# A change to a kernel

A Trainium2 kernel in raw Bass. Each change is traced through the code before it is run; then its result is given, and at the end why.

## The inputs

From the reference program:

~~~python
D_MODEL = 1024
BATCH = 1
SEQ = 256
DEPTH = 1
GRID_W = 64
CTX_LEN = 256
N_MOD = 6
EPS = 1e-6
F_GROUPS = 8
F_GROUP_DIM = 128
F_WIDTH = F_GROUPS * F_GROUP_DIM
D_INNER = 2 * D_MODEL
HEAD_DIM = 64
N_HEADS = D_INNER // HEAD_DIM
N_GROUPS = 4
HEADS_PER_GROUP = N_HEADS // N_GROUPS
D_STATE = 128
BC_WIDTH = N_GROUPS * D_STATE
CONV_K = 5
CHUNK = 128
N_EXPERTS = 32
TOP_K = 4
D_FF = D_MODEL
SWIGLU_LIMIT = 7.0
SWIGLU_ALPHA = 1.702
MOE_BLOCK = 128
OFF_X = 0
OFF_BF = OFF_X + D_INNER
OFF_BB = OFF_BF + BC_WIDTH
OFF_DT = OFF_BB + BC_WIDTH
OFF_CF = OFF_DT + 2 * N_HEADS
OFF_CB = OFF_CF + BC_WIDTH
OFF_Z = OFF_CB + BC_WIDTH
OFF_F = OFF_Z + D_INNER
OFF_GF = OFF_F + F_WIDTH
OFF_GS = OFF_GF + D_MODEL
IN_COLS = OFF_GS + D_MODEL
XB_CH = OFF_DT
CONV_CH = XB_CH + 2 * BC_WIDTH
DEPTH_2 = 2
GROUP = D_MODEL // N_GROUPS
CHUNK_2 = 64
HGRN_HEADS = 4
GLA_HEADS = 4
GLA_KEY = GROUP // (2 * GLA_HEADS)
GLA_GATE_RANK = 16
GLA_GATE_NORM = 16.0
RWKV_HEADS = 4
RWKV_DECAY_RANK = 64
def setup_inputs(seed=0):
    out = dict(first_inputs(seed))
    for name, value in second_inputs(seed + 1).items():
        if name != "x":
            out[name + "_2"] = value
    return out
def setup_inputs(seed=0):
    import zlib
    import numpy as np
    out = dict(_drawn_inputs(seed))
    spreads = {}
    factors = {'ctx': 2.69,
     'c_ctx': 2.869,
     'conv_b': 4.05,
     'ssd_norm_w': 2.67,
     'b_router': 3.187,
     'b_gate_up': 8.0,
     'b_down': 6.454,
     'ln1_g_2': 2.701,
     'ln2_g_2': 3.417,
     'ln2_b_2': 3.505,
     'hgrn_lb_logits_2': 5.695,
     'hgrn_norm_g_2': 22.452,
     'gla_gate_b_2': 7.056,
     'gla_norm_g_2': 23.291,
     'rwkv_w2_2': 7.322,
     'rwkv_a0_2': 6.337,
     'rwkv_k_k_2': 26.453,
     'rwkv_k_a_2': 7.441,
     'rwkv_r_k_2': 5.085,
     'rwkv_lnx_g_2': 22.822,
     'rwkv_lnx_b_2': 31.46,
     'rwkv_v0_2': 8.0,
     'rwkv_v1_2': 3.509,
     'rwkv_v2_2': 3.426}
    for name, (base, spread) in spreads.items():
        noise = np.random.default_rng([zlib.crc32(name.encode()), seed]).standard_normal(out[name].shape)
        drawn = base * np.exp(spread * noise) if base else spread * noise
        out[name] = jnp.asarray(drawn.astype(out[name].dtype))
    for name, factor in factors.items():
        out[name] = (out[name] * factor).astype(out[name].dtype)
    return out
~~~

## The kernel

This version passes the check below. Parts that the changes do not touch are left out, as marked.

~~~python
import concourse.bass as bass
from concourse import mybir
from contextlib import ExitStack
import numpy as np
F32 = mybir.dt.float32
ALU = mybir.AluOpType
ACT = mybir.ActivationFunctionType
D = 1024
KT = D // 128
N = 256
NHEAD = 32
D_IN = 2048
# ... lines 13 to 18 left out
TILES2 = ([(c, 128) for c in range(0, 1536, 128)] + [(1536, 16), (1552, 128), (1680, 128)]
          + [(1808 + 128 * i, 128) for i in range(8)] + [(2832, 32)] + [(2864 + 128 * i, 128) for i in range(8)])
CHUNKS2 = [(20, 24), (16, 20), (12, 16), (0, 4), (8, 12), (4, 8), (24, 28), (28, 32)]
# ... lines 22 to 29 stand in the diff
    _at += _k
assert _at == 8 * len(ORDER2)
VECS = [("b_mod", 48), ("norm1_w", 8), ("norm2_w", 8), ("conv_w", 160), ("conv_b", 32),
# ... lines 33 to 41 left out
def constants():
# ... lines 43 to 48 left out
    one = [("ident", r == c), ("TU", r <= c), ("SL", r > c), ("TL", r >= c), ("SU", r < c), ("ones", r >= 0 * c),
           ("head", (r // 64 == c // 64) / 64.0), ("dft", np.concatenate([cs[:128], cs[128:]], 1)),
           ("dfc", np.cos(tf) * s), ("dfs", np.sin(tf) * s), ("iota", 0 * r + c),
           ("rows2", r % 32 == np.arange(2)[None, :]), ("eps", 0 * r + np.array([[1e-6, 1e-5, 64e-5]]))]
# ... lines 53 to 55 left out
    same = (r // 64) == (c // 64)
    su, iu = same & (r < c), same & (r <= c)
    lev = [((c // n) % 2 == 1) & (r // n == c // n - 1) for n in (1, 2, 4, 8, 16, 32)]
# ... lines 59 to 65 left out
    two = [("ret", np.concatenate(dec, 1)), ("rwm", np.concatenate([su, iu, su, iu], 1)),
           ("lev", np.concatenate(lev, 1)), ("keep", np.broadcast_to(i2[None, :] % 64 != 0, (128, 256))), ("rot", rot),
           ("inv", np.tile(inv, 4)[:, None]), ("alpha", (r == c) * ALPHA)]
    out = []
    for part in (one, two):
        at, where, cols = 0, {}, []
# ... lines 72 to 78 left out
def vector_rows(a):
    def rows(ap):
        names = " ".join("abc"[:len(ap.shape)])
        flat = ap.rearrange(f"{names} -> ({names})") if len(ap.shape) > 1 else ap
        return flat.rearrange("(r w) -> r w", w=128)
    out = []
    def add(at, ap, lo=0):
# ... lines 86 to 97 left out
        elif name in ("hgrn_norm_g_2", "gla_norm_g_2"):
# ... lines 99 to 115 left out
        self.n, self.i, self.per, self.at = 0, None, 0, 0
    def enter(self, i, per):
        self.i, self.per, self.at = i, per, self.n
# ... lines 119 to 124 left out
def build(nc, a, out, where1, where2):
    ctx = ExitStack()
    with ctx:
# ... lines 128 to 130 left out
        def S(name):
            if name not in sems:
                sems[name] = ctx.enter_context(nc.semaphore(name))
            return sems[name]
        P = [ctx.enter_context(nc.psum_tensor(f"P{i}", [128, 512], F32)) for i in range(8)]
# ... lines 136 to 143 left out
        def k1(n):
            at, w = where1[n]
            return C1[:, at:at + w]
        def reg(at, *dims):
            v = R[:, at:at + int(np.prod(dims))]
            if len(dims) == 2:
                v = v.rearrange("p (a b) -> p a b", a=dims[0])
            if len(dims) == 3:
                v = v.rearrange("p (a b c) -> p a b c", a=dims[0], b=dims[1])
            return v
# ... lines 154 to 159 left out
        H = reg(24576, 2, 4, 512)
# ... lines 161 to 194 left out
        B0 = SPB
# ... lines 196 to 255 left out
        PT = reg(2048, 32, N)
        mixT = reg(10240, KT, N)
        C2 = reg(12288, a["const2"].shape[1])
        def k2(n):
            at, w = where2[n]
            return C2[:, at:at + w]
        fT = PT[:, 2:4, :]
        lg2 = PT[:, 12, :]
        qT = reg(5888, 3, N)
# ... lines 265 to 279 stand in the diff
        Bt = reg(B0 + 2560, 2, N)
        Kt = reg(B0 + 3072, 2, N)
# ... lines 282 to 285 left out
        LM = reg(B0 + 5632, 8, 512)
# ... lines 287 to 291 left out
        XI = reg(B0 + 11776, 8, 128)
# ... lines 293 to 296 left out
        gr = reg(B0 + 15360, 2, N)
# ... lines 298 to 354 left out
        jobs = [("xin", 8), ("ss1", 1), ("tab", (NTAB + 3) // 4), ("xb", 32), ("dt", 1), ("seg", 4), ("z", 8),
                ("ytr", 8), ("gs", 8), ("u", 4), ("ff1", 8), ("ff2", 4), ("gf", 8), ("four", 8), ("wo", 8),
# ... lines 357 to 363 stand in the diff
                jobs += [("rt1", 2), ("ht1", 4), ("rkn1", 1), ("xm", 8)]
            jobs += [(f"lbA{l}", 1), (f"lbB{l}", 1)]
        jobs += [("fin", 8)]
        START, at = {}, 0
        for name, k in jobs:
# ... lines 369 to 375 stand in the diff
            return ap[0][bass.ds(e, 1)].rearrange("a b c -> (a b) c")
        def a_units(e):
# ... lines 378 to 384 left out
        def dense_halves(e):
            off = 128 * FFE
            cols = slice(off * e, off * (e + 1))
            us = []
# ... lines 389 to 394 left out
        STEPS = ["ang_ready", "rw_shift", "wa_ready", "kk_sq", "v_shift", "cum", "cum_prev", "vm", "abk_ready", "rkr_ready",
                 "inv_end", "o_ready", "o_sq", "hsq", "qk_ready", "rc_sq", "mix_ready"]
# ... lines 397 to 400 left out
        def mixed(name, l):
            return len(STEPS) * l + STEPS.index(name) + 1
        LEVELS = 6
        SPANS = (0, 1, 2, 4, 8, 16, 32, 64, 128)
        def halves(x, n):
# ... lines 406 to 413 stand in the diff
        flags = st[:, 8:10].bitcast(mybir.dt.int32)
        def sweeps(eng, run, i):
# ... lines 416 to 578 left out
        def _(pe):
            cu, tick, ffc = Count(), Count(), Count()
            ident = k1("ident")
            def mm(out, lhsT, rhs, start=True, stop=True):
                return nc.tensor.matmul(out, lhsT, rhs, start=start, stop=stop, skip_group_check=True)
            def turn(out, in_):
                return nc.tensor.transpose(out, in_, ident[0:in_.shape[0], 0:in_.shape[0]])
# ... lines 586 to 595 left out
            def job(stage, i):
                n = START[stage] + i
                assert n == tick.n, (stage, i, n, tick.n)
                tick.n += 1
                if i == 0 and n:
                    pe.wait_ge(S("mm_free"), n)
                elif stage in PAIRED:
                    pe.wait_ge(S("mm_free"), n - 1)
                elif n >= 4:
                    pe.wait_ge(S("mm_free"), n - 3)
                return psum(stage, n)
# ... lines 607 to 611 left out
            def done(last):
                last.then_inc(S("mm_done"), 1)
# ... lines 614 to 616 left out
            def empty_all():
                pe.wait_ge(S("mm_free"), tick.n)
# ... lines 619 to 631 left out
            def total(stage, i, lhsT, srcs):
                b = job(stage, i)
                for k, s in enumerate(srcs):
                    last = mm(b[:, 0:s.shape[1]], lhsT, s, k == 0, k == len(srcs) - 1)
                done(last)
# ... lines 637 to 736 left out
            def decays(i, nx):
                d, step, c, g = SSD[i]
                tk = slice(128 * (c - 2), 128 * (c - 2) + 128)
                pe.wait_ge(S("A1_ready"), nx + 1)
                if nx:
                    pe.wait_ge(S("CB_ready"), nx)
                    pe.wait_ge(S("EX_ready"), nx)
                mm(P[4][:, 0:128], Bf[:, 4 * d + g, tk], Cf[:, 4 * d + g, tk])
                for h in range(8):
                    last = mm(P[5 + h // 4][:, 128 * (h % 4):128 * (h % 4) + 128], A1[:, 128 * h:128 * h + 128],
                              k1("TL" if d else "TU"))
                last.then_inc(S("seg_done"), 1)
            for i, (d, step, c, g) in enumerate(SSD):
                if step >= 2:
                    tk = slice(128 * (c - 2), 128 * (c - 2) + 128)
# ... lines 752 to 756 left out
                    mm(P[0][:, :], Cf[:, 4 * d + g, tk], H[:, d, g, :]).then_inc(S("yo_done"), 1)
# ... lines 758 to 1063 left out
            def project(l, name):
                for q in range(*FILL[name]):
                    j, k = q // KT, q % KT
                    i, (c0, w) = ORDER2[j], chunk2(l, j // 4)
                    t0, tw = TILES2[i]
                    if k == 0:
                        if j % 4 == 0:
                            held[0] = unit()
                        if l or j >= 2:
                            pe.wait_ge(S("p_free"), 32 * l + j - 1)
                    if j == 0:
                        pe.wait_ge(S("x_ready"), KT * 2 * l + k + 1)
                    if k == 2 and j % 4 == 0 and j:
                        pe.wait_ge(S("p_done"), 32 * l + j)
                        pe.sem_inc(S("unit_used"), 1)
                    last = mm(P[j % 2][0:tw, 0:N], wproj(held[0], w, k, t0 - c0, t0 - c0 + tw), xT[:, k, :], k == 0, k == KT - 1)
                    if k == KT - 1:
                        last.then_inc(S("p_done"), 1)
                    if q == 8 * 32 - 1:
                        pe.wait_ge(S("p_done"), 32 * (l + 1))
                        pe.sem_inc(S("unit_used"), 1)
            def flat(x):
                return x.rearrange("p a b -> p (a b)")
            for l in range(2):
# ... lines 1088 to 1105 left out
                pe.wait_ge(S("vector_step"), mixed("kk_sq", l))
                total(f"kkn{l}", 0, k1("head"), [flat(kks)])
                project(l, "vmA")
                if l:
                    pe.wait_ge(S("vector_step"), mixed("v_shift", l))
# ... lines 1111 to 1121 left out
                pe.wait_ge(S("vector_step"), mixed("abk_ready", l))
# ... lines 1123 to 1130 left out
                for i in range(8):
                    b = job(f"lm{l}", i)
                    h, q = i // 2, i % 2
                    hp, t, tk = slice(64 * (h % 2), 64 * (h % 2) + 64), h // 2, slice(128 * q, 128 * q + 128)
# ... lines 1135 to 1139 left out
                pe.wait_ge(S("vector_step"), mixed("rkr_ready", l))
# ... lines 1141 to 1159 left out
                pe.wait_ge(S("vector_step"), mixed("inv_end", l))
                for c in range(4):
                    q, o = c // 2, slice(64 * (c % 2), 64 * (c % 2) + 64)
                    tk, n = slice(64 * c, 64 * c + 64), 4 * l + c
                    pe.wait_ge(S("S_ready"), 5 * l + c + 1)
                    fresh = True
                    for r in range(2):
                        for h in range(4):
                            hp, t, hv = slice(64 * (h % 2), 64 * (h % 2) + 64), h // 2, slice(64 * h, 64 * h + 64)
# ... lines 1169 to 1180 left out
                    for h in range(4):
                        hv = slice(64 * h, 64 * h + 64)
# ... lines 1183 to 1187 left out
                    for r in range(2):
                        for h in range(4):
                            hp, t, hv = slice(64 * (h % 2), 64 * (h % 2) + 64), h // 2, slice(64 * h, 64 * h + 64)
# ... lines 1191 to 1195 left out
                            for z, (row, lhsT, rhs) in enumerate(three):
                                if row == r:
                                    last = mm(P[6][hp, 256 * t + 64 * c:256 * t + 64 * c + 64], lhsT, rhs,
                                              h % 2 in fresh, z == 2)
                                    fresh -= {h % 2}
                            if c % 2 == r:
                                mm(P[7][hp, 64 * t:64 * t + 64], tok[o, 0, q, hv], Ut[o, hv], t == 0, False)
                                last = mm(P[7][hp, 64 * t:64 * t + 64], tok[o, 1, q, hv], tok[o, 2, q, hv], False, True)
                        if not r:
# ... lines 1205 to 1254 stand in the diff
                if not l:
                    pe.wait_ge(S("consts2"), 32)
                for i in range(2):
                    total(f"rot{l}", i, k2("rot"), [flat(PT[:, 24 + 2 * i:26 + 2 * i, :])])
                b = job(f"rv{l}", 0)
                for c in range(2):
                    for t in range(2):
                        last = turn(b[:, 256 * c + 128 * t:256 * c + 128 * t + 128], PT[:, 28 + t, 128 * c:128 * c + 128])
                done(last)
                pe.wait_ge(S("vector_step"), mixed("qk_ready", l))
                for i in range(8):
                    h, q = i // 2, i % 2
                    hp, t = slice(64 * (h % 2), 64 * (h % 2) + 64), h // 2
# ... lines 1268 to 1270 left out
                for h in range(4):
                    hp, hv = slice(64 * (h % 2), 64 * (h % 2) + 64), slice(64 * h, 64 * h + 64)
# ... lines 1273 to 1277 left out
                pe.wait_ge(S("vector_step"), mixed("rc_sq", l))
                total(f"rnB{l}", 0, k1("head"), [flat(rq)])
                pe.wait_ge(S("vector_step"), mixed("mix_ready", l))
# ... lines 1281 to 1313 left out
            def mark(ins, name):
                c = counts.setdefault(name, Count())
                c.n += 1
                ins.then_inc(S(name), 1)
                eng.wait_ge(S(name), c.value(c.n))
# ... lines 1319 to 1323 left out
        def _(dve):
# ... lines 1325 to 1327 left out
            def V(ins):
                mark(ins, "dve")
            def F(n, ins):
                ins.then_inc(S("mm_free"), 1)
                dve.wait_ge(S("mm_free"), n + 1)
            def ready(stage, i=0):
                n = START[stage] + i
                dve.wait_ge(S("mm_done"), n + 1)
                return n, psum(stage, n)
            def tt(out, a_, b_, op=ALU.mult):
                return v.tensor_tensor(out=out, in0=a_, in1=b_, op=op)
            def ts(out, in_, s1, s2, op0=ALU.mult, op1=ALU.add):
                return v.tensor_scalar(out, in_, s1, s2, op0, op1)
            def stt(out, in0, s, in1, op0=ALU.mult, op1=ALU.mult):
                return v.scalar_tensor_tensor(out=out, in0=in0, scalar=s, in1=in1, op0=op0, op1=op1)
            def flat(x):
                return x.rearrange("p a b -> p (a b)")
# ... lines 1345 to 1347 left out
            def over(k, x):
                return x.unsqueeze(1).to_broadcast([128, k, x.shape[1]])
# ... lines 1350 to 1433 left out
            for d, step, c, g in SSD:
                hs = slice(32 * d + 8 * g, 32 * d + 8 * g + 8)
# ... lines 1436 to 1448 left out
                if step < 3:
# ... lines 1450 to 1452 left out
                    else:
                        hv = H[:, d, g, :].rearrange("p (h e) -> p h e", h=8)
# ... lines 1455 to 1523 left out
                    V(v.tensor_tensor_scan(pre, k1("ones")[:, 0:ne], eq, 0.0, ALU.mult, ALU.add))
# ... lines 1525 to 1544 left out
                V(v.tensor_tensor_scan(start, k1("ones")[:, 0:ne], cnt, 0.0, ALU.mult, ALU.add))
# ... lines 1546 to 1580 left out
            def a_sweep(p):
# ... lines 1582 to 1584 left out
                def gate64(x, n):
# ... lines 1586 to 1588 left out
                    ts(gl64, gl64, 7.0, None, ALU.min, ALU.bypass).then_inc(S("a_gl64"), 1)
                def gate32(x, n):
# ... lines 1591 to 1594 left out
                    ts(g, g, 7.0, None, ALU.min, ALU.bypass).then_inc(S("a_gl32"), 1)
# ... lines 1596 to 1721 left out
            for l in range(2):
# ... lines 1723 to 1747 left out
                dve.wait_ge(S("p_free"), 32 * l + 4)
# ... lines 1749 to 1753 left out
                for i in range(3):
                    n, b = ready(f"lr{l}", i)
                    if i < 2:
                        bias = col(("rwkv_w0_2", "rwkv_a0_2")[i], 2 * l, 2).unsqueeze(2).to_broadcast([128, 2, N])
# ... lines 1758 to 1762 left out
                dve.wait_ge(S("p_free"), 32 * l + 7)
# ... lines 1764 to 1766 left out
                dve.wait_ge(S("p_free"), 32 * l + 8)
# ... lines 1768 to 1785 left out
                    mark(v.tensor_copy(vfk, PT[:, 19:21, :]), "vector_step")
# ... lines 1787 to 1799 left out
                dve.wait_ge(S("p_free"), 32 * l + 12)
# ... lines 1801 to 1815 left out
                dve.wait_ge(S("mm_free"), START[f"tk{l}"] + 3)
                for lev in range(LEVELS + 1):
                    m = 2 * (LEVELS * l + lev)
                    for s_ in range(2):
# ... lines 1820 to 1824 left out
                        if lev < LEVELS:
                            if lev:
                                dve.wait_ge(S("inv_y"), m + s_ - 1)
                            x_ = tt(XI[:, four, :], LM[:, four, 0:128], over(4, k2("lev")[:, 128 * lev:128 * lev + 128]))
# ... lines 1829 to 1846 left out
                for c in range(4):
                    dve.wait_ge(S("SO_done"), 4 * l + c + 1)
# ... lines 1849 to 1852 left out
                    if c == 0:
                        n, b = ready(f"gate{l}")
                        F(n, ts(ga_, b[:, 0:N], col("gla_gate_b_2", l), None, ALU.add, ALU.bypass))
                        mark(stt(gb_, ga_, -1.0, ga_, ALU.mult, ALU.max), "abs")
                        dve.wait_ge(S("scalar_step"), scalar("hsig", l))
                        V(tt(qT[:, 0:2, :], qT[:, 0:2, :], PT[:, 0:2, :]))
                        if l:
                            V(ts(lbc[:, 2:4], lbc[:, 0:2], -1.0, 1.0))
                            for t in range(2):
                                V(ts(fT[:, t, :], fT[:, t, :], lbc[:, 2 + t:3 + t], lbc[:, t:t + 1]))
# ... lines 1863 to 1869 stand in the diff
                        dve.wait_ge(S("ln"), l + 2)
                        V(stt(ga_, ga_, 0.0, gb_, ALU.min, ALU.subtract))
                        V(ts(lg2, ga_, 1.0 / 16, None, ALU.mult, ALU.bypass))
# ... lines 1873 to 1955 stand in the diff
                V(ts(cosT, cosT, -2.0, 1.0))
                V(tt(qk, PT[:, 24:28, :], over(4, cosT)))
                for i in range(2):
                    n, b = ready(f"rot{l}", i)
                    F(n, tt(rsw[:, 2 * i:2 * i + 2, :], b[:, :].rearrange("p (t n) -> p t n", t=2), over(2, sinT)))
                mark(tt(qk, qk, rsw, ALU.add), "vector_step")
                rooted()
                dve.wait_ge(S("scalar_step"), scalar("hg_sig", l))
                V(tt(hg[:, 0:2, :], hg[:, 0:2, :], PT[:, 6:8, :]))
# ... lines 1965 to 1975 left out
                for h in range(4):
                    n, b = ready(f"ro{l}", h)
                    hp = slice(64 * (h % 2), 64 * (h % 2) + 64)
# ... lines 1979 to 2007 left out
        def _(act_):
            mark, note = marker(act_)
            roots = [0]
            def fn(out, in_, f, **kw):
                return nc.scalar.activation(out, in_, f, **kw)
            def A(ins):
                mark(ins, "act")
            def F(n, ins):
                ins.then_inc(S("mm_free"), 1)
                act_.wait_ge(S("mm_free"), n + 1)
            def ready(stage, i=0):
                n = START[stage] + i
                act_.wait_ge(S("mm_done"), n + 1)
                return n, psum(stage, n)
            def eps(i):
                return k1("eps")[:, i:i + 1]
            def inverse_root(x):
                mark(fn(x, x, ACT.Exp, scale=-0.5), "rooted")
# ... lines 2026 to 2036 left out
            def flat(x):
                return x.rearrange("p a b -> p (a b)")
# ... lines 2039 to 2049 left out
            for at, lo, src in a["vec_dmas"]:
                r = at % 128
                act_.dma_start(vload[r:r + src.shape[0], at // 128, lo:lo + src.shape[1]], src).then_inc(S("vecs"), 16)
            for dst, src in ((dtb[:, :], a["dt_bias"]), (av, a["a_log"])):
                act_.dma_start(dst, src.rearrange("a b c -> a (b c)").to_broadcast([128, 64])).then_inc(S("rows"), 16)
            act_.dma_start(dskip, a["d_skip"].to_broadcast([128, 32])).then_inc(S("rows"), 16)
# ... lines 2056 to 2135 left out
            def a_sweep(p):
                def gate(x, n):
                    act_.wait_ge(S("a_gl64"), x.at(1, n + 1))
                    fn(sg64, gl64, ACT.Sigmoid, scale=1.702).then_inc(S("a_sg64"), 1)
                def gate_low(x, n):
                    act_.wait_ge(S("a_g32"), x.at(1, n + 1))
                    wait(act_, "a_act32", x.at(1, n))
                    fn(gl32[0:64, :], P[1][64:128, :], ACT.Copy).then_inc(S("a_shg"), 1)
                def gate_sig(x, n):
                    act_.wait_ge(S("a_gl32"), x.at(1, n + 1))
                    fn(sg32[0:64, :], gl32[0:64, :], ACT.Sigmoid, scale=1.702).then_inc(S("a_sg32"), 1)
# ... lines 2147 to 2154 left out
                for x in visits(act_, p):
                    act_.wait_ge(S("a_u32"), x.at(1, 1))
                    fn(ul32[0:64, :], P[3][64:128, :], ACT.Copy).then_inc(S("a_shu"), 1)
                    act_.wait_ge(S("a_t32"), x.at(1, 1))
                    fn(aT32, P[5][:, 0:256], ACT.Copy).then_inc(S("a_t32c"), 1)
# ... lines 2160 to 2165 left out
                    fn(ys32[0:64, :], P[7][64:128, :], ACT.Copy).then_inc(S("a_shy"), 1)
# ... lines 2167 to 2213 left out
            def project(l, upto):
                while held[0] < 32 * l + upto:
                    j = held[0] % 32
                    w = TILES2[ORDER2[j]][1]
                    act_.wait_ge(S("p_done"), held[0] + 1)
                    fn(PT[0:w, ORDER2[j], :], P[j % 2][0:w, 0:N], ACT.Copy).then_inc(S("p_free"), 1)
                    held[0] += 1
                    act_.wait_ge(S("p_free"), held[0])
            def tiles(name):
                return FILL[name][1] // KT
            for l in range(2):
# ... lines 2225 to 2228 left out
                act_.wait_ge(S("vector_step"), mixed("rw_shift", l))
# ... lines 2230 to 2233 left out
                act_.wait_ge(S("vector_step"), mixed("wa_ready", l))
# ... lines 2235 to 2237 left out
                act_.wait_ge(S("mm_free"), START[f"kkn{l}"] + 1)
                A(fn(flat(t3), flat(t3), ACT.Ln))
                inverse_root(flat(t3))
                project(l, tiles("vmB"))
                act_.wait_ge(S("vector_step"), mixed("cum", l))
                A(fn(cl, tn, ACT.Exp))
                mark(fn(Bt, tn, ACT.Exp, scale=-1.0), "scalar_step")
                act_.wait_ge(S("vector_step"), mixed("cum_prev", l))
                mark(fn(tm, kks, ACT.Exp), "scalar_step")
                project(l, 12)
                if l:
                    act_.wait_ge(S("vector_step"), mixed("vm", l))
# ... lines 2250 to 2253 left out
                        project(l, tiles("tk"))
# ... lines 2255 to 2259 left out
                for lev in range(LEVELS):
                    for s_ in range(2):
                        act_.wait_ge(S("inv_y"), 2 * (LEVELS * l + lev) + s_ + 1)
# ... lines 2263 to 2265 left out
                for c in range(4):
# ... lines 2267 to 2273 left out
                    if c == 0:
                        A(fn(qT[:, 0:2, :], PT[:, 0:2, :], ACT.Sigmoid))
                        mark(fn(fT, fT, ACT.Sigmoid), "scalar_step")
                    elif c == 1:
                        act_.wait_ge(S("abs"), l + 2)
                        mark(fn(cum[:, 1, :], cum[:, 1, :], ACT.Exp, scale=-1.0), "exp_neg")
                    elif c == 2:
                        act_.wait_ge(S("one_more"), l + 2)
                        mark(fn(cum[:, 1, :], cum[:, 1, :], ACT.Ln), "ln")
# ... lines 2283 to 2302 stand in the diff
                    log_of(f"hn{l}", i, flat(hr4)[:, 512 * i:512 * i + 512], 2 * N, 1.0, 0)
                inverse_root(flat(hr4))
                act_.wait_ge(S("vector_step"), mixed("qk_ready", l))
                mark(fn(rsw[:, 0:2, :], PT[:, 30:32, :], ACT.Sigmoid), "scalar_step")
                log_of(f"rnB{l}", 0, flat(ang[:, 0:2, :]), 2 * N, 1.0, 1)
                inverse_root(flat(ang[:, 0:2, :]))
# ... lines 2309 to 2319 left out
        def _(pool):
            mark, note = marker(pool)
            g_ = nc.gpsimd
            def Gm(ins):
                mark(ins, "pool")
            def tt(out, a_, b_, op=ALU.mult):
                return g_.tensor_tensor(out=out, in0=a_, in1=b_, op=op)
            def over(k, x):
                return x.unsqueeze(1).to_broadcast([128, k, x.shape[1]])
# ... lines 2329 to 2336 left out
            def steps(i, nx):
                d, step, c, g = SSD[i]
                hs = slice(32 * d + 8 * g, 32 * d + 8 * g + 8)
# ... lines 2340 to 2343 left out
            for i, (d, step, c, g) in enumerate(SSD):
                hs = slice(32 * d + 8 * g, 32 * d + 8 * g + 8)
# ... lines 2346 to 2363 left out
            pool.dma_start(rb, a["b_router"].to_broadcast([128, NEXP])).then_inc(S("router"), 16)
# ... lines 2365 to 2376 left out
            def a_sweep(p):
                def offset(e):
                    return pool.value_load(offs[0:1, bass.ds(e + 32 * p, 1)], min_val=0, max_val=NEXP * 32)
                def turn(value):
                    wait(pool, "a_pool", value)
                    pool.sem_inc(S("a_pool"), 1)
                def spread(x, w, c0):
                    big, low = bias64[w], bias32[w]
                    for i, (out_, row, count) in enumerate(((big, 32, 128), (low, 32, 64), (big, 0, 64), (low, 0, 32))):
                        turn(x.at(18, 2 * (c0 + i)))
                        g_.partition_broadcast(out_[0:count, :], brow[64 * w + row:64 * w + row + 1, :], channels=count)                            .then_inc(S("a_pool"), 1)
                def columns(x, n, before):
                    off = offset(x.expert(n))
                    turn(before)
                    g_.tensor_copy(XG2[:, (x.s + n) % 2], XS[:, :, bass.ds(off, CAP0)]).then_inc(S("a_pool"), 1)
# ... lines 2392 to 2428 left out
            def m_sweep(p):
                def offset(e):
                    return pool.value_load(offs[0:1, bass.ds(e + 32 * p, 1)], min_val=0, max_val=2 * N)
                def columns(x, n):
                    off = offset(x.expert(n))
                    g_.tensor_copy(XG2[:, (x.s + n) % 2], XSm[:, :, bass.ds(off, CAP0)]).then_inc(S("m_xg"), 1)
# ... lines 2435 to 2475 left out
            pool.dma_start(posi, a["positions_2"].to_broadcast([128, N])).then_inc(S("consts2"), 16)
            small_weights(0)
            for l in range(2):
# ... lines 2479 to 2487 stand in the diff
                else:
                    pool.dma_start(wr[:, :, 0:8], a["moe_router_2"][0].rearrange("(k p) e -> p k e", p=128))\
                        .then_inc(S("router"), 16)
                if l:
                    mark(g_.iota(iota1[:, 0:512], [[1, 512]], base=1, channel_multiplier=0, allow_small_or_imprecise_dtypes=True),
                         "pool_set")
                    pool.wait_ge(S("mm_free"), START["ht1"] + 4)
                    mark(g_.memset(XSm[:, :, 2 * N:MROWS], 0.0), "pool_set")
# ... lines 2496 to 2515 left out
~~~

## The check

Each version is built for the chip and then run in the instruction-level simulator with its race detector on. The run must end, and the outputs must be finite and agree with the reference within bounds. A version can fail by a data race, a semaphore race, a deadlock, NaN or inf, wrong values, a read of memory that it has not written, or a refusal by the build. The simulator fills memory that was never written with NaN and refuses most reads of bytes that still belong to an earlier tile.

## Change 1, to the kernel above

~~~diff
--- before.py
+++ after.py
@@ -22,8 +22,9 @@
 ORDER2 = [i for t0, t1 in CHUNKS2 for i in range(t0, t1)]
 FILLS = ([("start", 56), ("lr", 2), ("kk", 14), ("vmA", 8), ("vmB", 4), ("abk", 28), ("tk", 3)]
          + [(f"lm{i}", 2) for i in range(8)]
-         + [(f"{x}{lev}", 3) for lev in range(6) for x in ("y", "t")]
-         + [(f"{x}{c}", 6) for c in range(4) for x in ("w", "u", "s")] + [("gnA", 7), ("gnB", 10)])
+         + [(f"{x}{lev}", k) for lev in range(6) for x, k in (("y", 1), ("t", 2))]
+         + [(f"{x}{c}", k) for c in range(4) for x, k in (("w", 2), ("u", 2), ("s", 3))] + [("gnA", 4), ("gnB", 7)]
+         + [(f"g{i}", 7) for i in range(1, 9)] + [("go", 12)])
 FILL, _at = {}, 0
 for _n, _k in FILLS:
     FILL[_n] = (_at, _at + _k)
@@ -265,15 +266,17 @@
         kT = reg(6656, 3, N)
         cum = reg(7424, 3, N)
         vtg = reg(B0, 2, 512)
-        df = [reg(B0 + 1536 + 768 * i, 3, N) for i in range(2)]
-        Qr = [reg(B0 + 3072 + 384 * i, 3, 128) for i in range(2)]
-        Kl = [reg(B0 + 5632 + 768 * i, 3, N) for i in range(2)]
-        t01 = reg(1280, 3, 1)
-        Sg = reg(B0 + 8720, 8, 384)
-        g1t = reg(B0 + 11792, 4, N)
-        g2t = reg(B0 + 12816, 4, N)
-        hg = reg(B0 + 7168, 4, N)
-        hr4 = reg(B0 + 13840, 4, N)
+        qbd = [reg(B0 + 2560, 2, 2 * N), reg(B0 + 9728, 4, N)]
+        df = [reg(B0 + 17024, 3, N), reg(1280, 3, N)]
+        t01 = reg(B0 + 17792, 3, 1)
+        Sg = reg(B0 + 11776, 8, N)
+        Sx = reg(B0 + 5632, 8, 128)
+        Kl = [reg(B0 + 6656 + 768 * i, 3, N) for i in range(2)]
+        Qr = [[reg(at, 2, N), reg(at + 512, 4, 128)] for at in (B0 + 8192, B0 + 10752)]
+        g1t = reg(B0 + 3584, 4, N)
+        g2t = reg(B0 + 4608, 4, N)
+        hg = reg(B0 + 13824, 4, N)
+        hr4 = reg(B0 + 14848, 4, N)
         kp = reg(B0 + 512, 2, N)
         vv = reg(B0 + 1024, 2, N)
         AR = reg(B0 + 1536, 2, 2, N)
@@ -357,7 +360,7 @@
                 ("ss2", 1), ("rt0", 2), ("ht0", 4), ("wT0", 1), ("rkn0", 1), ("xs", 16), ("ss3", 1)]
         for l in range(2):
             jobs += [(f"lr{l}", 3), (f"kkn{l}", 1), (f"vmA{l}", l), (f"vmB{l}", l), (f"tk{l}", 3), (f"lm{l}", 8), (f"rkv{l}", 1),
-                     (f"gate{l}", 1), (f"vt{l}", 2), (f"gnA{l}", 1), (f"gnB{l}", 1), (f"hn{l}", 2),
+                     (f"gate{l}", 1), (f"vt{l}", 2), (f"gnA{l}", 1), (f"gnB{l}", 1), (f"sd{l}", 2), (f"hn{l}", 2),
                      (f"rot{l}", 2), (f"rv{l}", 1), (f"rs{l}", 8), (f"ro{l}", 4), (f"rnA{l}", 1), (f"rnB{l}", 1),
                      (f"out{l}", 8), (f"laA{l}", 1), (f"laB{l}", 1)]
             if l:
@@ -369,7 +372,7 @@
             START[name] = at
             at += k
         PAIRED = {f"{x}{l}" for l in range(2)
-                  for x in ("lr", "kkn", "vmA", "vmB", "tk", "lm", "rkv", "gate", "vt", "gnA", "gnB")}
+                  for x in ("lr", "kkn", "vmA", "vmB", "tk", "lm", "rkv", "gate", "vt", "gnA", "gnB", "sd")}
         def psum(stage, n):
             return P[2 + n % 2] if stage in PAIRED else P[n % 4]
         def one_expert(ap, e):
@@ -406,8 +409,8 @@
             flat_ = x.rearrange("p u t -> p (u t)")
             v = flat_.rearrange("p (b s x) -> p b s x", s=2, x=n)
             return v[:, :, 0, :], v[:, :, 1, :]
-        def gl_bank(i, h):
-            return P[4 + h % 2 + 2 * (i % 2)] if h < 4 else P[h - 4]
+        def gl_bank(i, g):
+            return P[4 + 2 * (i % 2) + g]
         block = ctx.enter_context(nc.Block())
         def half(slot, h):
             return WS[:, 2 * slot + h] if slot < 3 else WX[:, 2 * (slot - 3) + h]
@@ -1205,50 +1208,59 @@
                             fence(last)
                     last.then_inc(S("SO_done"), 1)
                     project(l, f"s{c}")
-                    if c == 1:
-                        pe.wait_ge(S("p_free"), 32 * l + 24)
-                        for z in range(2):
-                            b = job(f"vt{l}", z)
-                            for i, t in enumerate((4, 5, 10, 11)):
-                                last = turn(b[:, 128 * i:128 * i + 128], PT[:, t, 128 * z:128 * z + 128])
-                            done(last)
+                pe.wait_ge(S("p_free"), 32 * l + 22)
+                for z in range(2):
+                    b = job(f"vt{l}", z)
+                    for i, t in enumerate((4, 5, 10, 11)):
+                        last = turn(b[:, 128 * i:128 * i + 128], PT[:, t, 128 * z:128 * z + 128])
+                    done(last)
                 project(l, "gnA")
                 pe.wait_ge(S("vector_step"), mixed("o_ready", l))
                 total(f"gnA{l}", 0, k1("head"), [flat(oT)])
                 project(l, "gnB")
                 pe.wait_ge(S("vector_step"), mixed("o_sq", l))
                 total(f"gnB{l}", 0, k1("head"), [flat(tm)])
-                pe.wait_ge(S("p_free"), 32 * (l + 1))
-                empty_all()
-                for i, n in enumerate(SPANS):
-                    pe.wait_ge(S("gl_qk"), 9 * l + i + 1)
-                    if i >= 2:
-                        pe.wait_ge(S("gl_out"), 9 * l + i - 1)
-                    for h in range(8):
-                        if h == 4 and i:
-                            pe.wait_ge(S("gl_out"), 9 * l + i)
-                        hp = slice(64 * (h % 2), 64 * (h % 2) + 64) if h < 4 else slice(32 * (h - 4), 32 * (h - 4) + 32)
-                        u, j = (h // 2, h // 2) if h < 4 else (2, 0)
-                        bank = gl_bank(i, h)
-                        if n == 0:
+                pe.wait_ge(S("qk_diag"), l + 1)
+                for g in range(2):
+                    b = job(f"sd{l}", g)
+                    if g == 0:
+                        last = mm(b[:, :], k1("head"), flat(qT[:, 0:2, :]))
+                    else:
+                        for h in range(4):
+                            hk, hp = slice(32 * h, 32 * h + 32), slice(64 * (h % 2), 64 * (h % 2) + 64)
+                            last = mm(b[hp, N * (h // 2):N * (h // 2) + N], k1("ones")[hk, 0:64], qT[hk, 2, :])
+                    done(last)
+                for i in range(1, 9):
+                    n = SPANS[i]
+                    pe.wait_ge(S("gl_qk"), 8 * l + i)
+                    if i >= 3:
+                        pe.wait_ge(S("gl_out"), 8 * l + i - 2)
+                    kl, (qh, qg) = Kl[i % 2], Qr[i % 2]
+                    qh = qh.rearrange("p h (u t) -> p h u t", u=2)
+                    for u in range(3):
+                        g = u // 2
+                        hs = slice(2 * u, 2 * u + 2) if u < 2 else slice(0, 4)
+                        q = qh[:, :, u, :] if u < 2 else qg
+                        b = gl_bank(i, g)
+                        if n == 128:
+                            last = mm(b[:, :].rearrange("p (h x) -> p h x", h=4)[:, hs, :], kl[:, u, 0:128], q)
+                        else:
+                            keys = 64 if n == 64 else 128
                             for c in range(2):
-                                tk = slice(128 * c, 128 * c + 128)
-                                last = mm(bank[:, 256 * j + 128 * c:256 * j + 128 * c + 128], kT[hp, u, tk], qT[hp, u, tk])
-                        elif n == 128:
-                            last = mm(bank[:, 128 * j:128 * j + 128], Kl[i % 2][hp, u, 0:128], Qr[i % 2][hp, u, :])
-                        else:
-                            for c in range(2):
-                                last = mm(bank[:, 128 * j + 64 * c:128 * j + 64 * c + 64],
-                                          Kl[i % 2][hp, u, 128 * c:128 * c + 128], Qr[i % 2][hp, u, 64 * c:64 * c + 64])
+                                last = mm(b[0:keys, :].rearrange("p (h c x) -> p h c x", h=4, c=2)[:, hs, c, :],
+                                          kl[:, u, 128 * c:128 * c + keys], q[:, :, 64 * c:64 * c + 64])
                     last.then_inc(S("gl_score"), 1)
-                pe.wait_ge(S("gl_out"), 9 * l + 9)
+                    project(l, f"g{i}")
+                pe.wait_ge(S("gl_out"), 8 * l + 8)
                 for h in range(8):
                     hp, hv = slice(64 * (h % 2), 64 * (h % 2) + 64), slice(64 * h, 64 * h + 64)
                     o = P[6 + h // 4][hp, 256 * (h // 2 % 2):256 * (h // 2 % 2) + 256]
                     mm(o[:, 0:128], vtg[:, 0, hv], Sg[:, h, 0:128])
-                    mm(o[:, 128:256], vtg[:, 0, hv], Sg[:, h, 256:384], True, False)
+                    mm(o[:, 128:256], vtg[:, 0, hv], Sx[:, h, :], True, False)
                     last = mm(o[:, 128:256], vtg[:, 1, hv], Sg[:, h, 128:256], False, True)
                 last.then_inc(S("gl_mixed"), 1)
+                project(l, "go")
+                pe.wait_ge(S("p_free"), 32 * (l + 1))
                 pe.wait_ge(S("vector_step"), mixed("hsq", l))
                 for i in range(2):
                     total(f"hn{l}", i, k1("head"), [flat(g1t)[:, 512 * i:512 * i + 512]])
@@ -1863,7 +1875,7 @@
                         mark(ts(kT[:, 0:2, :], fT, -1.0, 1.0), "f_ready")
                     elif c == 1:
                         V(v.tensor_copy(kT[:, 2, :], PT[:, 9, :]))
-                        mark(ts(qT[:, 2, :], PT[:, 8, :], 32.0 ** -0.5, None, ALU.mult, ALU.bypass), "gl_qk")
+                        mark(ts(qT[:, 2, :], PT[:, 8, :], 32.0 ** -0.5, None, ALU.mult, ALU.bypass), "gl_in")
                         dve.wait_ge(S("exp_neg"), l + 2)
                         mark(ts(gb_, gb_, 1.0, None, ALU.add, ALU.bypass), "one_more")
                     elif c == 2:
@@ -1873,83 +1885,60 @@
                         dve.wait_ge(S("scalar_step"), scalar("f_log", l))
                         for u, src in enumerate((fT[:, 0, :], fT[:, 1, :], lg2)):
                             V(v.tensor_tensor_scan(cum[:, u, :], k2("keep"), src, 0.0, ALU.mult, ALU.add))
-                        V(tt(t01, cum[:, :, 63:64], cum[:, :, 127:128], ALU.add))
+                        mark(tt(t01, cum[:, :, 63:64], cum[:, :, 127:128], ALU.add), "gl_cum")
                 mark(v.tensor_copy(flat(oT), P[6][:, :]), "vector_step")
                 n, b = ready(f"gnA{l}")
                 F(n, tt(flat(oT), flat(oT), b[:, :], ALU.subtract))
                 mark(tt(tm, oT, oT), "vector_step")
-                def differ(i):
-                    n = SPANS[i]
-                    d = df[i % 2]
-                    if n < 64:
-                        c_, d_ = (x.rearrange("p u t -> p (u t)").rearrange("p (b z) -> p b z", z=2 * n) for x in (cum, d))
-                        last = tt(d_, c_, c_[:, :, n - 1:n].to_broadcast([128, 384 // n, 2 * n]), ALU.subtract)
-                    elif n == 64:
-                        c_, d_ = halves(cum, n)[0], halves(d, n)[0]
-                        last = tt(d_, c_, c_[:, :, 63:64].to_broadcast([128, 6, 64]), ALU.subtract)
-                    else:
-                        V(tt(d[:, :, 0:64], cum[:, :, 0:64], t01.to_broadcast([128, 3, 64]), ALU.subtract))
-                        V(tt(d[:, :, 64:128], cum[:, :, 64:128], cum[:, :, 127:128].to_broadcast([128, 3, 64]), ALU.subtract))
-                        V(v.tensor_copy(d[:, :, 128:192], cum[:, :, 128:192]))
-                        last = tt(d[:, :, 192:256], cum[:, :, 192:256], cum[:, :, 191:192].to_broadcast([128, 3, 64]), ALU.add)
-                    mark(last, "gl_diff")
+                def pieces(x, n, side):
+                    return x.rearrange("p h (b s x) -> p h b s x", s=2, x=n)[:, :, :, side, :]
+                def weigh(i):
+                    n, d = SPANS[i], df[i % 2]
+                    dve.wait_ge(S("gl_exp"), 8 * l + i)
+                    if i >= 3:
+                        dve.wait_ge(S("gl_score"), 8 * l + i - 2)
+                    for g, (h, us) in enumerate(((2, slice(0, 2)), (4, slice(2, 3)))):
+                        decay = halves(d[:, us, :], n)[1].unsqueeze(1)
+                        blocks = decay.shape[2]
+                        V(tt(Qr[i % 2][g].rearrange("p h (b x) -> p h b x", x=n), pieces(qbd[g], n, 1),
+                             decay.to_broadcast([128, h, blocks, n])))
+                    mark(tt(halves(Kl[i % 2], n)[0], halves(kT, n)[0], halves(d, n)[0]), "gl_qk")
                 def gather_scores(i):
                     n = SPANS[i]
-                    dve.wait_ge(S("gl_score"), 9 * l + i + 1)
-                    if n == 0:
-                        for h in range(6):
-                            bank = gl_bank(i, h if h < 2 else h + 2)
-                            if h < 2:
-                                o = Sg[:, h:h + 3:2, 0:256].rearrange("p g (c n) -> p g c n", c=2)
-                                x_ = bank[:, :].rearrange("p (g c n) -> p g c n", g=2, c=2)
-                                m_ = k1("ident").unsqueeze(1).unsqueeze(1).to_broadcast([128, 2, 2, 128])
-                            else:
-                                o = Sg[:, h + 2, 0:256].rearrange("p (c n) -> p c n", c=2)
-                                x_ = bank[:, 0:256].rearrange("p (c n) -> p c n", c=2)
-                                m_ = over(2, k1("ident"))
-                            last = tt(o, x_, m_)
-                            if h < 5:
-                                V(last)
-                    else:
-                        for h in range(8):
-                            bank = gl_bank(i, h)
-                            j = 128 * (h // 2 if h < 4 else 0)
-                            if n == 128:
-                                last = v.tensor_copy(Sg[:, h, 256:384], bank[:, j:j + 128])
-                            elif n == 64:
-                                last = v.tensor_copy(Sg[0:64, h, 0:256].rearrange("p (c s x) -> p c s x", s=2, x=n)[:, :, 1, :],
-                                                     bank[0:64, j:j + 128].rearrange("p (c x) -> p c x", x=n))
-                            else:
-                                o = Sg[:, h, 0:256].rearrange("p (c b s x) -> p c b s x", c=2, s=2, x=n)[:, :, :, 1, :]
-                                x_ = bank[:, j:j + 128].rearrange("p (c b x) -> p c b x", c=2, x=n)
-                                m_ = k2("lev")[:, 128 * (i - 1):128 * i].bitcast(mybir.dt.int32)
-                                m_ = m_.rearrange("p (b s x) -> p b s x", s=2, x=n)[:, :, 1, :]
-                                last = v.copy_predicated(o, m_.unsqueeze(1).to_broadcast([128, 2, 64 // n, n]), x_)
-                            if h < 7:
-                                V(last)
-                    mark(last, "gl_out")
-                differ(1)
+                    dve.wait_ge(S("gl_score"), 8 * l + i)
+                    for g in range(2):
+                        b, so = gl_bank(i, g), Sg[:, 4 * g:4 * g + 4, :].rearrange("p h (c t) -> p (h c) t", c=2)
+                        if n == 128:
+                            last = v.tensor_copy(Sx[:, 4 * g:4 * g + 4, :], b[:, :].rearrange("p (h x) -> p h x", h=4))
+                        elif n == 64:
+                            last = v.tensor_copy(so[0:64, :, 64:128], b[0:64, :].rearrange("p (h x) -> p h x", h=8))
+                        else:
+                            m_ = k2("lev")[:, 128 * (i - 1):128 * i].bitcast(mybir.dt.int32)
+                            m_ = m_.rearrange("p (b s x) -> p b s x", s=2, x=n)[:, :, 1, :]
+                            last = v.copy_predicated(pieces(so, n, 1), m_.unsqueeze(1).to_broadcast([128, 8, 64 // n, n]),
+                                                     b[:, :].rearrange("p (h b x) -> p h b x", h=8, x=n))
+                        if g:
+                            mark(last, "gl_out")
+                        else:
+                            V(last)
+                weigh(1)
                 rooted()
                 for t in range(2):
                     V(stt(oT[:, t, :], oT[:, t, :], col("rwkv_lnx_g_2", 2 * l + t), gr[:, t, :]))
                     V(stt(oT[:, t, :], oT[:, t, :], col("rwkv_lnx_b_2", 2 * l + t), ga[:, t, :], ALU.add, ALU.add))
                 V(tt(mixT[:, 4:6, :], mixT[:, 4:6, :], oT))
-                dve.wait_ge(S("kl_zero"), 2 * (l + 1))
-                for i in range(1, 10):
+                n, b = ready(f"sd{l}", 0)
+                F(n, stt(flat(g2t[:, 0:2, :]), b[:, :], 64.0, flat(PT[:, 4:6, :])))
+                n, b = ready(f"sd{l}", 1)
+                F(n, tt(flat(g2t[:, 2:4, :]), b[:, :], flat(PT[:, 10:12, :])))
+                dve.wait_ge(S("gl_zero"), l + 1)
+                for i in range(2, 10):
                     if i < 9:
-                        n = SPANS[i]
-                        if i < 8:
-                            differ(i + 1)
-                        dve.wait_ge(S("gl_exp"), 8 * l + i)
-                        if i >= 3:
-                            dve.wait_ge(S("gl_score"), 9 * l + i - 1)
-                        V(tt(Qr[i % 2].rearrange("p u t -> p (u t)").rearrange("p (b x) -> p b x", x=n),
-                             halves(qT, n)[1], halves(df[i % 2], n)[1]))
-                        mark(tt(halves(Kl[i % 2], n)[0], halves(kT, n)[0], halves(df[i % 2], n)[0]), "gl_qk")
+                        weigh(i)
                     gather_scores(i - 1)
                 dve.wait_ge(S("gl_mixed"), l + 1)
                 for i in range(2):
-                    V(v.tensor_copy(g2t[:, 2 * i:2 * i + 2, :], P[6 + i][:, :].rearrange("p (t n) -> p t n", t=2)))
+                    V(tt(flat(g2t[:, 2 * i:2 * i + 2, :]), flat(g2t[:, 2 * i:2 * i + 2, :]), P[6 + i][:, :], ALU.add))
                 mark(tt(g1t, g2t, g2t), "vector_step")
                 dve.wait_ge(S("scalar_step"), scalar("sin_ready", l))
                 V(tt(cosT, cosT, cosT))
@@ -2283,20 +2272,25 @@
                         act_.wait_ge(S("f_ready"), l + 1)
                         mark(fn(fT, fT, ACT.Ln), "scalar_step")
                     project(l, tiles(f"s{c}"))
-                    if c == 1:
-                        for z in range(2):
-                            n, b = ready(f"vt{l}", z)
-                            F(n, fn(vtg[:, z, :], b[:, :], ACT.Copy))
-                project(l, 32)
-                n, b = ready(f"gnB{l}")
-                F(n, fn(flat(gr), b[:, :], ACT.Ln, scale=1.0, bias=eps(2)))
-                inverse_root(flat(gr))
-                for i in range(1, 9):
+                def decays(i):
                     n, d = SPANS[i], df[i % 2]
                     act_.wait_ge(S("gl_diff"), 8 * l + i)
                     left, right = halves(d, n)
                     A(fn(right, halves(cum, n)[1] if n == 64 else right, ACT.Exp))
                     mark(fn(left, left, ACT.Exp, scale=-1.0), "gl_exp")
+                for z in range(2):
+                    n, b = ready(f"vt{l}", z)
+                    F(n, fn(vtg[:, z, :], b[:, :], ACT.Copy))
+                decays(1)
+                project(l, tiles("gnB"))
+                n, b = ready(f"gnB{l}")
+                F(n, fn(flat(gr), b[:, :], ACT.Ln, scale=1.0, bias=eps(2)))
+                inverse_root(flat(gr))
+                decays(2)
+                for i in range(3, 9):
+                    decays(i)
+                    project(l, tiles(f"g{i - 2}"))
+                project(l, 32)
                 A(fn(hg[:, 0:2, :], PT[:, 6:8, :], ACT.Sigmoid))
                 mark(fn(hg[:, 2:4, :], PT[:, 13:15, :], ACT.Sigmoid), "scalar_step")
                 for i in range(2):
@@ -2479,9 +2473,38 @@
                 pool.wait_ge(S("vector_step"), mixed("abk_ready", l))
                 for x in (TI, TT):
                     mark(g_.tensor_copy(x, over(8, k1("ident"))), "ti_ready")
-                pool.wait_ge(S("SO_done"), 4 * (l + 1))
-                for x in Kl:
-                    mark(g_.memset(x, 0.0), "kl_zero")
+                pool.wait_ge(S("vector_step"), mixed("inv_end", l))
+                for x in qbd:
+                    Gm(g_.memset(x, 0.0))
+                mark(g_.memset(Sg, 0.0), "gl_zero")
+                pool.wait_ge(S("gl_in"), l + 1)
+                for h in range(2):
+                    hk = slice(64 * h, 64 * h + 64)
+                    Gm(g_.tensor_copy(qbd[0][hk, h, :], qT[hk, 0:2, :].rearrange("p u t -> p (u t)")))
+                for h in range(4):
+                    hk = slice(32 * h, 32 * h + 32)
+                    Gm(g_.tensor_copy(qbd[1][hk, h, :], qT[hk, 2, :]))
+                mark(tt(qT, qT, kT), "qk_diag")
+                def differ(i):
+                    n = SPANS[i]
+                    d = df[i % 2]
+                    if n < 64:
+                        c_, d_ = (x.rearrange("p u t -> p (u t)").rearrange("p (b z) -> p b z", z=2 * n) for x in (cum, d))
+                        last = tt(d_, c_, c_[:, :, n - 1:n].to_broadcast([128, 384 // n, 2 * n]), ALU.subtract)
+                    elif n == 64:
+                        c_, d_ = halves(cum, n)[0], halves(d, n)[0]
+                        last = tt(d_, c_, c_[:, :, 63:64].to_broadcast([128, 6, 64]), ALU.subtract)
+                    else:
+                        Gm(tt(d[:, :, 0:64], cum[:, :, 0:64], t01.to_broadcast([128, 3, 64]), ALU.subtract))
+                        Gm(tt(d[:, :, 64:128], cum[:, :, 64:128], cum[:, :, 127:128].to_broadcast([128, 3, 64]), ALU.subtract))
+                        Gm(g_.tensor_copy(d[:, :, 128:192], cum[:, :, 128:192]))
+                        last = tt(d[:, :, 192:256], cum[:, :, 192:256], cum[:, :, 191:192].to_broadcast([128, 3, 64]), ALU.add)
+                    mark(last, "gl_diff")
+                pool.wait_ge(S("gl_cum"), l + 1)
+                for i in range(1, 9):
+                    if i >= 3:
+                        pool.wait_ge(S("gl_qk"), 8 * l + i - 2)
+                    differ(i)
                 pool.wait_ge(S("vector_step"), mixed("mix_ready", l))
                 if l == 0:
                     small_weights(1)
~~~

### Trace

1. Hunks in order.
   - FILLS: new counts, plus g1..g8 and go.
   - Buffers: new places for qbd, df, t01, Sg, Sx, Kl, Qr, g1t, g2t, hg, hr4.
   - Jobs: `sd` (2), also added to PAIRED (P2/P3). `gl_bank` uses only P4..P7.
   - PE: `vt` moves after the c loop; sd matmuls added; full-K score matmuls; fills inside the gl loop; `empty_all()` removed.
   - DVE: `gl_in` and `gl_cum` marks; `weigh`; merged gathers; sd evictions into g2t.
   - ACT: `decays` interleaved with `project`.
   - Pool: qbd and Sg zeroing, qbd copies, `qk_diag`, `differ`; the `kl_zero` memsets are gone.

2. FILLS total: 56+2+14+8+4+28+3 = 115; lm 16 gives 131; 6·3 gives 149; 4·7 gives 177; gnA and gnB give 188; 8·7 gives 244; go gives 256. `assert _at == 8 * len(ORDER2)` holds.

3. Does `vt` read PT tiles 4, 5, 10, 11 in time? ORDER2 puts tiles 8..11 at 16..19 and 4..7 at 20..23, so tile 5 is position 21. PE waits `p_free` 32l+22; by s3, 177//8 = 22 tiles are complete, and ACT's `project(l, tiles("s3"))` evicts 22.

4. Fewer fills come before c == 1, where DVE reads PT 8 and 9 (positions 16, 17). Is that still ordered? DVE has waited `SO_done` 4l+2. PE started j=19 at q=152, inside u0 (151..152), after waiting `p_free` ≥ 32l+18. Position 17 is evicted before that, so the read is ordered transitively.

5. Deadlock in the interleaved fill?
   - g1 covers q 188..194. j=24 at q=192 needs p_free 23, and ACT's `project(l, tiles("gnB"))` gives 188//8 = 23.
   - g2: j=25 at q=200 needs 24, from ACT after decays(3). That needs gl_diff 3, so Pool needs gl_qk 1. No cycle.
   - g5: j=27 at q=216 needs 26, from after decays(5), which needs only gl_qk 3.
   - g7: j=29 at q=232 needs 28, from after decays(8), which needs gl_qk 6. weigh(6) needs gl_score 4, already past.
   - g8: j=30 needs 29, from `project(l, 32)`; position 28 finished at q=231 in g7.
   The loop moves.

6. df reuse: Pool's differ(i) for i≥3 waits gl_qk i−2, which `weigh(i-2)` marks after its last read of that df. Qr and Kl: weigh(i) waits gl_score i−2. Banks: PE at i waits gl_out i−2. With i odd on P6/P7, i=1 follows `mark(v.tensor_copy(flat(oT), P[6][:, :])...)`, because weigh(1) sits later on DVE. These counts close.

7. Kl right halves are no longer zeroed. Do they matter? At n<64 the matmul takes all 128 keys, but `copy_predicated` takes only rows with r//n == c//n−1, which are left-half keys. At n=64 only `keys = 64` are used; at n=128, columns 0:128, all left. Kl spans B0+6656..8192, inside LM (5632..9728), which RWKV used earlier. The lines filling LM are left out.

8. Overlays. qbd[0] (2560..3584) lies exactly on Bt and Kt; Sg (11776..13824) starts on XI; Pool waits `inv_end`. hr4 (14848..15872) covers gr (15360..15872), read by the `stt` into oT before `hsq`. Other owners (9728..11776, 3584..5632, 1280..2048, 17024 up) stand in omitted lines and cannot be settled.

9. Shapes: qbd[0] is [128,2,512]; at n=1 `pieces` gives [128,2,256,1] against decay [128,1,256,1] broadcast to h=2, and Qr takes 256 columns. At n=128 there are 2 blocks of 128. q is [128,2,128], cut by c to 64; b viewed as h=4, c=2, x=64 fills 512. Gather views (h c)=8 by 64 match. The Pool copies stay on their own partitions and in SBUF.

10. Diagonal terms. sd g=0: `mm(b[:, :], k1("head"), flat(qT[:, 0:2, :]))`, full K=128, scaled by 64 on DVE. Sound.

11. sd g=1 runs `mm(b[hp, N * (h // 2):...], k1("ones")[hk, 0:64], qT[hk, 2, :])` with hk = 32h..32h+31.
   - h=0: rows 0..31, output partitions 0..63, columns 0..255.
   - h=1: rows 32..63, partitions 64..127, columns 0..255.
   - h=2: rows 64..95, partitions 0..63, columns 256..511.
   - h=3: rows 96..127, partitions 64..127, columns 256..511.
   All four target the one bank b (P2 or P3). Can h=0 and h=2 overlap? They sit in different row groups, and nothing stands between them but h=1, also in another row group. The Trainium skill's tensor engine page has such tiles run concurrently, about 4 ns apart, while N=256 columns stream far longer.

12. Does queue order suffice? The Trainium skill's PSUM page says different row tiles must not access one PSUM bank at the same time, that software must keep them apart, and that two such writes of one tiling mode into one bank × quadrant raise a collision. Completion in program order does not remove the overlapping access.

13. Is there a fence? None in the loop; `done(last)` comes only after h=3. The kernel elsewhere splits the state loop by row half (`for r in range(2)`) with `fence(last)`, and the removed gl code gave each row group its own bank (`P[4 + h % 2 ...]`, `P[h - 4]`). The new score matmuls avoid row tiles with block-diagonal qbd. Only this loop mixes row tiles in one bank.

14. The rest: sd job order (i=0 waits mm_free n; DVE's F waits n+1) is sound. `gl_mixed` uses full K and waits gl_out 8. hn uses banks 0..3 after `p_free` 32(l+1), which covers the removed wait.

15. Weighing: counts, shapes and fills hold; some overlays rest on omitted lines. The unfenced row tiles at sd g=1 occur in both layers on every schedule, first at l=0. The forecast is an unordered PSUM bank conflict between the h=0 and h=2 matmuls.

Verdict before the run: it fails with a data race (chance of passing: 16 in 100).

### Result

The version failed with a data race.

~~~text
PsumBankConflict: PSUM bank conflict (core 0): PE WRITE(P3) and the earlier PE WRITE(P3) both use PSUM bank 3, partitions 0-31, and nothing orders them: the earlier instruction is PE instruction #5466 and engine PE is only synchronized with PE instructions through #5464. PSUM collision: two Tensor Engine matmuls from different row tiles (stationary operands at SBUF partitions 0 and 64, tiling mode 32x64) write the same PSUM bank quadrant (partitions 0-63 and 0-63) without ordering. The PE array runs different row tiles of one tiling mode concurrently; on trn2 this is NRT error 1004 (PSUM_COLLISION) at 4 or more fp32 columns per matmul and silently wrong sums at 1-2 columns.
Prior Instruction I-9732 :  PE Matmult wait:S[mm_free]>=158 out=[dt.float32@P3_set:[[512, 64], [1, 256]]] in=[dt.float32@R_set+6400:[[33280, 32], [1, 256]], dt.float32@C1_set+640:[[2309, 32], [1, 64]]] start_tensor_calc=True stop_tensor_calc=True tile_size=(32, 64) tile_position=(0, 0) 
Current Instruction I-9734 :  PE Matmult out=[dt.float32@P3_set+256:[[512, 64], [1, 256]]] in=[dt.float32@R_set+2136320:[[33280, 32], [1, 256]], dt.float32@C1_set+148416:[[2309, 32], [1, 64]]] start_tensor_calc=True stop_tensor_calc=True tile_size=(32, 64) tile_position=(64, 0) 
~~~

## Trying a fix

Step 11 found it: I-9732 (h=0, row tile 0) and I-9734 (h=2, row tile 64) both write P3, partitions 0-63, with PE synchronized only through #5464. A repair can order h=0 and h=1 before h=2 and h=3; the kernel's `fence(last)` does so.

~~~diff
--- before.py
+++ after.py
@@ -1230,4 +1230,6 @@
                             hk, hp = slice(32 * h, 32 * h + 32), slice(64 * (h % 2), 64 * (h % 2) + 64)
                             last = mm(b[hp, N * (h // 2):N * (h // 2) + N], k1("ones")[hk, 0:64], qT[hk, 2, :])
+                            if h == 1:
+                                fence(last)
                     done(last)
                 for i in range(1, 9):
~~~

PE waits for the h=1 matmul, and with it h=0, before h=2 starts, so both conflicting pairs are ordered; h=0 beside h=1 and h=2 beside h=3 use different quadrants. `done(last)` still marks h=3. The fence's body is left out, but the state loop uses it likewise. The main risk is a later fault in the reused buffers or the score loop, which the stopped run had not reached; a pass is likelier. Chance of passing: 77 in 100.

The patched version passed the check.

The run confirms that `fence(last)` after h = 1 removes the conflict and that no later fault showed; the patched version was not run on a chip. The patch cures the fault and keeps the change whole. It gives up the overlap of h = 0 and h = 1 with h = 2 and h = 3, including that of h = 1 with h = 2, whose quadrants differ. The printed lines show no second place to mend.

## Why change 1 failed

The rule is on the Trainium skill's PSUM page: TensorE writes from different row tiles may not use one bank and quadrant at the same time, and software must order them. Before the change the diagonal scores came from the n = 0 span, where `gl_bank` gave each row group its own bank. The kernel would fail on a chip too: at 256 fp32 columns the page gives error 1004.

The trace in hindsight. Steps 11 to 13 decided it. A supporting phrase of step 13 is false: "Only this loop mixes row tiles in one bank". The printed state update, `mm(P[7][hp, 64 * t:64 * t + 64], tok[o, 0, q, hv], Ut[o, hv], ...)`, takes rows `o` at 0 or 64 into P7 as c changes. There `c % 2 == r` gives each row half its own pass, and `fence(last)` after the r = 0 pass and the `S_ready` wait at each c stand between the passes. The last clause of step 14 holds for the moved `p_free` wait alone. The removed `empty_all()` waits for `mm_free` at `tick.n`, and `job` makes that wait again at the first `hn`.

Steps 7 and 8 left overlays on omitted lines open. The patched version moves no buffer and passed, so those overlays drew no objection in the simulator.

To carry over. When small-K matmuls of one tiling mode at different start partitions are packed into one PSUM bank, check each pair of row tiles that no wait or explicit drain orders for a shared 32-partition quadrant; disjoint columns and queue order do not separate them.
